# A change to a kernel

A Trainium2 kernel in raw Bass. Each change is traced through the code before it is run; then its result is given, and at the end why.

## The inputs

From the reference program:

~~~python
D_MODEL = 1024
BATCH = 1
SEQ = 256
DEPTH = 2
CTX_LEN = 256
GRID_W = 64
EPS = 1e-6
GLA_HEADS = 4
GLA_DK = 128
GLA_DV = 256
GLA_LR = 16
GLA_TAU = 16.0
GLA_CHUNK = 64
ROPE_BASE = 10000.0
NA_HEADS = 8
NA_HD = 64
WIN_R = 8
WIN_C = 16
N_EXPERTS = 16
N_GROUPS = 4
EXPERTS_PER_GROUP = N_EXPERTS // N_GROUPS
TOP_K = 2
D_FF_EXPERT = 1024
MOE_BLOCK = 128
GLA_QK = GLA_HEADS * GLA_DK
GLA_V = GLA_HEADS * GLA_DV
NA_W = NA_HEADS * NA_HD
IN_SIZES = (GLA_QK, GLA_QK, GLA_V, GLA_V, 2 * GLA_LR, NA_W, NA_W, NA_W, D_MODEL, D_MODEL)
IN_COLS = sum(IN_SIZES)
kernel_name = 'hybrid_gla_natten_moe_prefix_dit'
_drawn_inputs = setup_inputs
def setup_inputs(seed: int = 0) -> dict:
    key = jax.random.key(seed)
    ks = jax.random.split(key, 24)
    D = D_MODEL
    def nrm(k, shape, s):
        return jax.random.normal(k, shape, jnp.float32) * s
    return {
        'x': nrm(ks[0], (BATCH, SEQ, D), 1.0),
        'c': nrm(ks[1], (BATCH, D), 1.0),
        'ctx': nrm(ks[2], (BATCH, CTX_LEN, D), 1.0),
        'c_ctx': nrm(ks[3], (D,), 1.0),
        'w_ada': nrm(ks[4], (DEPTH, D, 6 * D), 0.5 * D ** -0.5),
        'b_ada': nrm(ks[5], (DEPTH, 6 * D), 0.01),
        'norm1_w': 1.0 + nrm(ks[6], (DEPTH, D), 0.05),
        'norm2_w': 1.0 + nrm(ks[7], (DEPTH, D), 0.05),
        'w_in': nrm(ks[8], (DEPTH, D, IN_COLS), D ** -0.5),
        'w_gk_up': nrm(ks[9], (DEPTH, 2, GLA_LR, GLA_QK), GLA_LR ** -0.5),
        'b_gk': nrm(ks[10], (DEPTH, 2, GLA_QK), 0.1),
        'gla_norm_w': 1.0 + nrm(ks[11], (DEPTH, GLA_DV), 0.05),
        'rpb': nrm(ks[12], (DEPTH, NA_HEADS, 2 * WIN_R - 1, 2 * WIN_C - 1), 0.1),
        'w_bo_gla': nrm(ks[13], (DEPTH, GLA_V, D), GLA_V ** -0.5),
        'w_bo_na': nrm(ks[14], (DEPTH, NA_W, D), NA_W ** -0.5),
        'w_out': nrm(ks[15], (DEPTH, D, D), D ** -0.5),
        'w_router': nrm(ks[16], (D, N_EXPERTS), D ** -0.5),
        'b_router': nrm(ks[17], (N_EXPERTS,), 0.01),
        'w1': nrm(ks[18], (DEPTH, N_EXPERTS, D, D_FF_EXPERT), D ** -0.5),
        'w3': nrm(ks[19], (DEPTH, N_EXPERTS, D, D_FF_EXPERT), D ** -0.5),
        'w2': nrm(ks[20], (DEPTH, N_EXPERTS, D_FF_EXPERT, D), D_FF_EXPERT ** -0.5),
        'final_norm_w': 1.0 + nrm(ks[21], (D,), 0.05),
    }
def setup_inputs(seed=0):
    import zlib
    import numpy as np
    out = dict(_drawn_inputs(seed))
    spreads = {}
    factors = {'b_gk': 3.409, 'rpb': 17.163, 'gla_norm_w': 3.23}
    for name, (base, spread) in spreads.items():
        noise = np.random.default_rng([zlib.crc32(name.encode()), seed]).standard_normal(out[name].shape)
        drawn = base * np.exp(spread * noise) if base else spread * noise
        out[name] = __import__('jax').numpy.asarray(drawn.astype(out[name].dtype))
    for name, factor in factors.items():
        out[name] = (out[name] * factor).astype(out[name].dtype)
    return out
~~~

## The kernel

This version passes the check below. Parts that the changes do not touch are left out, as marked.

~~~python
from contextlib import ExitStack
import concourse.bass as bass
import numpy as np
from concourse import mybir
P = 128
D = 1024
KT = D // P
SEQ, CTX = 256, 256
TOK = SEQ + CTX
DEPTH = 2
GRID_W = 64
GROWS = SEQ // GRID_W
EPS = 1e-6
GH, DK, DV, LR = 4, 128, 256, 16
TAU = 16.0
CH = 64
NCH = TOK // CH
NH, HD = 8, 64
WIN_R, WIN_C = 8, 16
NE, NG, EPG = 16, 4, 4
FF = 1024
BLK = 64
MAXB = TOK * 2 // BLK + NE
XROWS = (MAXB + 2) * BLK
RPAD = 128
F32 = mybir.dt.float32
I32 = mybir.dt.int32
ALU = mybir.AluOpType
ACT = mybir.ActivationFunctionType
AX = mybir.AxisListType.X
BIG = 1e30
C_Q, C_K, C_V, C_G, C_LR = 0, 512, 1024, 2048, 3072
C_NQ, C_NK, C_NV, C_GA, C_GB = 3104, 3616, 4128, 4640, 5664
def weight_chunks():
    out = []
    for l in range(DEPTH):
        if l == 0:
            out += [(l, "ada", n) for n in range(4)]
        out += [(l, n, 0) for n in ("nq", "nk", "nv", "lr", "q", "k")] + [(l, "v", 0), (l, "v", 1)]
        out += [(l, "g", 0), (l, "g", 1)]
        for j in range(2):
            out += [(l, n, j) for n in ("ga", "bo", "gb", "bn")]
        out += [(l, "wo", 0), (l, "wo", 1)]
    return out
KIND = {"nq": (True, "act"), "nk": (True, "dve"), "nv": (False, "act"), "q": (False, "dve"), "k": (False, "dve"),
        "v": (False, "act"), "g": (False, "act"), "ga": (True, "act"), "bo": (True, "dve"), "gb": (True, "act"),
        "bn": (True, "dve"), "wo": (True, "dve")}
def q_tiles(l):
    return 4 if l < DEPTH - 1 else 2
def gemm_tiles(l, name):
    if KIND[name][0]:
        return 4
    return q_tiles(l) if name in ("q", "g") else 4
def jobs(l):
    ada = [(0, n) for n in range(4, 12)] + [(1, n) for n in range(4)] if l == 0 else [(1, n) for n in range(4, 12)]
    places = [(n, i) for n in ("nq", "nk", "nv") for i in (1, 3)]
    places += [("q", i) for i in range(gemm_tiles(l, "q"))] + [("k", i) for i in range(2)]
    out = {p: [("ada",) + a] for p, a in zip(places, ada)}
    for i, (al, n) in enumerate(ada[::4]):
        out.setdefault(("k", 1 + i), []).append(("col", al, n // 4))
    return out
def job_number(job):
    l, n = job[1:]
    return (n - 4 if l == 0 else 8 + n), (n - 4 if l == 0 else 8 + n if n < 4 else n - 4)
def bank_users(chunks):
    out = []
    for c, (l, name, n) in enumerate(chunks):
        if name in KIND:
            for i in range(gemm_tiles(l, name)):
                out.append(((c, i), i, KIND[name][1]))
                if n == 0:
                    out += [(job, (i + 2) % 4, "act" if job[0] == "ada" else "dve") for job in jobs(l).get((name, i), [])]
    return out
def bank_tables(chunks):
    count, evac, last, before, number, banks = {"act": 0, "dve": 0}, {}, {}, {}, {}, {}
    for n, (key, bank, e) in enumerate(bank_users(chunks)):
        count[e] += 1
        evac[key], before[key], number[key] = (e, count[e]), last.get(bank), n + 1
        last[bank], banks[key] = key, bank
    return evac, before, number, banks
def build(nc, x, c, ctx, c_ctx, w_ada, b_ada, norm1_w, norm2_w, w_in, w_gk_up, b_gk, gla_norm_w, rpb,
          w_bo_gla, w_bo_na, w_out, w_router, b_router, w1, w3, w2, final_norm_w, consts, out):
    CHUNKS = weight_chunks()
    EVAC, BEFORE, NUMBER, BANK = bank_tables(CHUNKS)
    RING = 2
    with ExitStack() as cm:
        def sb(name, shape, dt=F32):
            return cm.enter_context(nc.sbuf_tensor(name, shape, dt))
        def sem(name):
            return cm.enter_context(nc.semaphore(name))
        U = sb("units", [P, 12, 4096])
        xT = U[:, 0, :].rearrange("p (k t) -> p k t", k=KT)
        hT = U[:, 1, :].rearrange("p (k t) -> p k t", k=KT)
        ring = [U[:, 2 + r, :].rearrange("p (k n) -> p k n", k=8) for r in range(RING)]
        nqT = U[:, 4, 0:2048].rearrange("p (j t) -> p j t", j=4)
        nkT = U[:, 4, 2048:4096].rearrange("p (j t) -> p j t", j=4)
        O = U[:, 4, :].rearrange("p (i n) -> p i n", i=4)
        qk = U[:, 5, :].rearrange("p (a i n) -> p a i n", a=2, i=4)
        qkT = U[:, 6, :].rearrange("p (a h t) -> p a h t", a=2, h=GH)
        V = U[:, 7, :].rearrange("p (i n) -> p i n", i=4)
        gates = U[:, 8, :].rearrange("p (d i n) -> p d i n", d=2, i=4)
        glaT = U[:, 8, :].rearrange("p (k t) -> p k t", k=8)
        Pb = U[:, 9, 0:1024].rearrange("p (b n) -> p b n", b=2)
        PT = U[:, 9, 1024:3072].rearrange("p (b j q) -> p b j q", b=2, j=4)
        rtmp = U[:, 9, 3072:4096].rearrange("p (f n) -> p f n", f=2)
        S = U[:, 9, :].rearrange("p (d s e) -> p d s e", d=2, s=8)
        mT = U[:, 9, :].rearrange("p (k t) -> p k t", k=8)
        nv = U[:, 10, 0:2048].rearrange("p (i n) -> p i n", i=4)
        naT = U[:, 10, 2048:4096].rearrange("p (j t) -> p j t", j=4)
        tmp10 = U[:, 10, 0:2048]
        rt = U[:, 10, 0:1024]
        attP = tmp10[:, 0:512].rearrange("p (d i t) -> p d i t", d=2, i=4)
        attS = tmp10[:, 512:1024].rearrange("p (i t) -> p i t", i=4)
        junk = tmp10[:, 1024:1280]
        sg = tmp10[:, 0:1024].rearrange("p (b n) -> p b n", b=2)
        SG = U[:, 11, :].rearrange("p (a i t) -> p a i t", a=2, i=4)
        zero = U[:, 7, 1536:2560]
        bias = U[:, 11, :].rearrange("p (i h k) -> p i h k", i=2, h=NH)
        gt = U[:, 11, :].rearrange("p (d a t) -> p d a t", d=2, a=4)
        h2n = U[:, 11, :].rearrange("p (i n) -> p i n", i=4)
        xload = U[:, 5, :].rearrange("p (i n) -> p i n", i=4)
        adarow = U[:, 7, 0:1536]
        wada = U[:, 6, :].rearrange("p (k n) -> p k n", k=8)
        W1 = [U[:, 4:6, :].rearrange("p a (k n) -> p (a k) n", k=4), U[:, 8:10, :].rearrange("p a (k n) -> p (a k) n", k=4)]
        W3 = [U[:, 6:8, :].rearrange("p a (k n) -> p (a k) n", k=4), U[:, 10:12, :].rearrange("p a (k n) -> p (a k) n", k=4)]
        W2 = U[:, 2:4, :].rearrange("p a (k n) -> p (a k) n", k=4)
# ... lines 127 to 136 left out
        K = sb("constants", [P, 1361])
        ident = K[:, 0:128]
        ones = K[:, 128:256]
        cum = K[:, 256:768].rearrange("p (d a t) -> p d a t", d=2, a=2)
# ... lines 141 to 155 left out
        wr = sb("router_w", [P, KT, NE])
# ... lines 157 to 163 left out
        blocks = sb("expert_blocks", [P, 2, NE], I32)
        ps = cm.enter_context(nc.psum_tensor("ps", [P, 8, 512], F32))
        rp = nc.dram_tensor("bias_padded", [DEPTH, NH, 15, RPAD], F32, kind="Internal").ap()
        RW = 2 * GROWS - 1
        rx = nc.dram_tensor("bias_copies", [DEPTH, GRID_W, NH, RW, RPAD], F32, kind="Internal").ap()
        xbuf = nc.dram_tensor("dispatched", [XROWS, D], F32, kind="Internal").ap()
        ybuf = nc.dram_tensor("expert_out", [MAXB * BLK, D], F32, kind="Internal").ap()
# ... lines 171 to 188 left out
        s_rpz, s_rx = sem("bias_table_zeroed"), sem("bias_copies_made")
        a_row, a_sb, a_col = sem("ada_rows"), sem("ada_rows_copied"), sem("ada_columns")
        n_sq, n_sum, n_root, n_h, n_sh = (sem("norm_" + n) for n in ("squares", "sums", "root", "scaled", "shifted"))
        lr_ps, lr_sb, lr_tp, lr_T, gz, gl, gd = (sem(n) for n in (
            "lr_products", "lr_copied", "lr_turned", "lrT_copied", "gate_products", "gate_logs", "gates_made"))
        b_m = sem("bias_masked")
        na_sc, na_mx, na_e, na_p, na_tp, na_tc, na_o, na_oc = (sem(n) for n in (
            "na_scores", "na_max", "na_exp", "na_probs", "na_turned", "na_turned_copied", "na_out", "na_out_copied"))
        g_cum, g_exp, g_fac, g_kt, g_ktc, g_att, g_attm, g_ds, g_st, g_o, g_oc = (sem("gla_" + n) for n in (
            "sums", "exps", "factors", "kdecT", "kdec_copied", "att", "att_masked", "delta", "state", "out", "out_copied"))
        g_root, g_gated, g_t, g_tc_act, g_tc_dve = (sem("gla_" + n) for n in (
            "root", "gated", "out_turned", "turned_copied_act", "turned_copied_dve"))
        r_lg, r_aff, r_nat, r_natc, r_sel, r_rank, r_slot = (sem("route_" + n) for n in (
            "logits", "affinities", "turned", "copied", "selection", "ranks", "slots"))
        moe = [{n: sem(f"{n}_{l}") for n in (
            "x_in", "xT_ps", "xT_sb", "g_ps", "u_ps", "silu", "h_sb", "hT_ps", "hT_sb", "y_ps", "y_sb", "y_out",
            "w1_in0", "w1_in1", "w3_in0", "w3_in1", "w2_in", "scattered")} for l in range(DEPTH)]
        AHEAD = {"h_sb": 1, "hT_ps": 1, "y_ps": 1, "y_sb": 1, "y_out": 32}
        s_gather = [sem(f"gathered_{i}") for i in range(4)]
        c_z, c_t = sem("combined"), sem("combined_turned")
        f_t, f_c, s_out = sem("final_turned"), sem("final_copied"), sem("stored")
        STAGES = ("mix", "gla", "gate", "merge", "route", "experts", "combine")
        TOKENS_MET, MODS_MET = 3, 6
        def met_at(l, stage):
            return MODS_MET + 3 * (1 + len(STAGES) * l + STAGES.index(stage))
        def meet(eng, value):
            eng.drain().then_inc(met, 1)
            eng.wait_ge(met, value)
# ... lines 217 to 230 left out
        def chunk_view(cix):
            name, r = CHUNKS[cix][1], ring[cix % RING]
            return r[:, 0:4, :] if name == "bn" else r[:, :, 0:32] if name == "lr" else r
        def chunk_index(l, name, n=0):
            return CHUNKS.index((l, name, n))
        def used(cix):
            l, name, _ = CHUNKS[cix]
            if name in KIND:
                return acc_ready, NUMBER[cix, gemm_tiles(l, name) - 1]
            return s_wused, sum(CHUNKS[k][1] not in KIND for k in range(cix + 1))
        def scan_order(d):
            return [4, 5, 6, 7, 0, 1, 2, 3] if d == 0 else [7, 6, 5, 4, 3, 2, 1, 0]
        def streams(l):
            return [(0, 0, SEQ), (1, SEQ, TOK)][:q_tiles(l) // 2]
        def na_units(l):
            return [(h, s, i) for h in range(NH) for s in range(q_tiles(l) // 2) for i in range(2)]
        NA0 = [0, len(na_units(0))]
        GT0 = [0, GH * q_tiles(0)]
        NH0 = [0, 16, 32, 48, 56]
        QT0 = [0, q_tiles(0)]
        def mix_events(l):
            tiles = [(chunk_index(l, n, j), i) for n, j in (("q", 0), ("k", 0), ("v", 0), ("v", 1))
                     for i in range(gemm_tiles(l, n))]
            steps, ev, t = len(na_units(l)) + 3, [], 0
            for n, tile in enumerate(tiles):
                ev.append(("tile",) + tile)
                if CHUNKS[tile[0]][2] == 0:
                    ev += jobs(l).get((CHUNKS[tile[0]][1], tile[1]), [])
                while t < steps * (n + 1) // len(tiles):
                    ev.append(("na", t, 0))
                    t += 1
            return ev
        ZFILLS = 16 * ((XROWS + MAXB * BLK) // P)
        block = cm.enter_context(nc.Block())
        @block.sync
        def _(sp):
# ... lines 267 to 274 left out
            def load_chunk(cix):
                if cix >= RING:
                    sp.wait_ge(*used(cix - RING))
                sp.dma_start(chunk_view(cix), chunk_source(*CHUNKS[cix])).then_inc(s_w[cix % RING], 16)
            def load_expert(l, e, which, buf, name):
                w = {"w1": w1, "w3": w3, "w2": w2}[which][l]
                src = w[bass.ds(e, 1)].rearrange("a (k p) n -> p (a k) n", p=P)
                sp.dma_start(buf, src).then_inc(moe[l][name], 16)
            for l in range(DEPTH):
# ... lines 284 to 288 left out
                for cix in range(first, chunk_index(l, "wo", 1) + 1):
                    load_chunk(cix)
                    if (l, CHUNKS[cix][1]) == (0, "nq"):
                        sp.dma_start(wr[:], w_router.rearrange("(k p) e -> p k e", p=P)).then_inc(s_rw, 16)
                        sp.dma_start(br[:], b_router.rearrange("(a e) -> a e", a=1).to_broadcast([P, NE])).then_inc(s_rw, 16)
                    if CHUNKS[cix][1] == "gb":
# ... lines 295 to 297 left out
                        else:
                            load_expert(l, 0, "w3", W3[0], "w3_in0")
                    if CHUNKS[cix][1] == "nk":
                        if l == 0:
                            sp.wait_ge(met, TOKENS_MET)
                            sp.wait_ge(s_rx, 32)
                        for r in range(GROWS):
                            for kr in range(GROWS):
                                src = bass.AP(tensor=rx.tensor,
                                              offset=(l * GRID_W * NH * RW + GROWS - 1 - r + kr) * RPAD + GRID_W - 1,
                                              ap=[[NH * RW * RPAD - 1, GRID_W], [RW * RPAD, NH], [1, GRID_W]])
# ... lines 309 to 314 left out
                            sp.dma_start(up[16 * d:16 * d + 16, 512 * d:512 * d + 512], w_gk_up[l, d]).then_inc(s_par, 16)
                        sp.dma_start(up[32:33, :], b_gk[l].rearrange("(a d) n -> a (d n)", a=1)).then_inc(s_par, 16)
                        sp.dma_start(gnw[:], gla_norm_w[l].rearrange("(a e) -> a e", a=1).to_broadcast([P, DV])).then_inc(s_par, 16)
                m = moe[l]
                sp.wait_ge(met, met_at(l, "merge"))
                load_expert(l, 0, "w2", W2, "w2_in")
                load_expert(l, 1, "w1", W1[1], "w1_in1")
                sp.wait_ge(met, met_at(l, "route"))
                sp.wait_ge(m["scattered"], 16 * 2 * q_tiles(l))
                sp.wait_ge(m["xT_ps"], 1)
                load_expert(l, 1, "w3", W3[1], "w3_in1")
                with sp.Fori(0, NE // 2 - 1) as p:
                    b1 = sp.value_load(blocks[0:1, 1, bass.ds(2 * p + 1, 1)], min_val=0, max_val=MAXB)
                    sp.wait_ge(m["y_ps"], b1 + 1)
                    load_expert(l, 2 * p + 1, "w2", W2, "w2_in")
                    load_expert(l, 2 * p + 2, "w1", W1[0], "w1_in0")
                    load_expert(l, 2 * p + 2, "w3", W3[0], "w3_in0")
                    b2 = sp.value_load(blocks[0:1, 1, bass.ds(2 * p + 2, 1)], min_val=0, max_val=MAXB)
                    sp.wait_ge(m["y_ps"], b2 + 1)
                    load_expert(l, 2 * p + 2, "w2", W2, "w2_in")
                    load_expert(l, 2 * p + 3, "w1", W1[1], "w1_in1")
                    load_expert(l, 2 * p + 3, "w3", W3[1], "w3_in1")
                b1 = sp.value_load(blocks[0:1, 1, NE - 1:NE], min_val=0, max_val=MAXB)
                sp.wait_ge(m["y_ps"], b1 + 1)
                load_expert(l, NE - 1, "w2", W2, "w2_in")
            sp.wait_ge(f_c, 2)
            sp.dma_start(out[0].rearrange("(i p) n -> p i n", p=P), fin[:, 0:2, :]).then_inc(s_out, 16)
            sp.wait_ge(s_out, 16)
        @block.tensor
        def _(pe):
            def turn(dst, src, n=P):
                return nc.tensor.transpose(dst, src, ident[0:n, 0:n])
            def gemm_tile(cix, i):
                l, name, n = CHUNKS[cix]
                w, TQ = chunk_view(cix), q_tiles(l) * P
                if i == 0:
                    pe.wait_ge(s_w[cix % RING], 16 * (cix // RING + 1))
# ... lines 352 to 354 left out
                if KIND[name][0]:
                    src = {"bo": glaT, "bn": naT, "wo": mT}.get(name, hT)
                    N = TOK if name == "nk" else TQ
                    kk = 4 if name == "bn" else 8
                    for k in range(kk):
                        if name == "nq" and i == 0:
                            pe.wait_ge(n_sh, NH0[2 * l] + 2 * k + 2)
                        mm = nc.tensor.matmul(ps[:, i, 0:N], w[:, k, i * P:(i + 1) * P], src[:, k, 0:N],
                                              start=(k == 0), stop=(k == kk - 1))
                else:
                    for k in range(8):
                        mm = nc.tensor.matmul(ps[:, i, :], hT[:, k, i * P:(i + 1) * P], w[:, k, :],
                                              start=(k == 0), stop=(k == 7))
                mm.then_inc(acc_ready, 1)
            def modulate(dst, w):
                for k in range(KT):
                    for j in range(4):
                        mm = nc.tensor.matmul(dst[32 * j:32 * j + 32, :], csil[:, k, :], w[:, k, j * P:(j + 1) * P],
                                              start=(k == 0), stop=(k == KT - 1), skip_group_check=True)
                return mm
            def turn_modulations(dst, a0):
                for n in range(4):
                    mm = turn(dst[:, n * P:(n + 1) * P], adarow[:, (a0 + n) * P:(a0 + n + 1) * P])
                return mm
            def mod_job(job):
                bank = BANK[job]
                if BEFORE[job] is not None:
                    e, cnt = EVAC[BEFORE[job]]
                    pe.wait_ge(acc_free[e], cnt)
                if job[0] == "ada":
                    pe.wait_ge(s_ada, 16 * job_number(job)[0] + 16)
                    modulate(ps[:, bank, 0:P], wada).then_inc(acc_ready, 1)
                else:
                    last = ("ada", job[1], 4 * job[2] + 3)
                    pe.wait_ge(acc_free["act"], EVAC[last][1])
                    turn_modulations(ps[:, bank, :], job_number(("ada", job[1], 4 * job[2]))[1]).then_inc(acc_ready, 1)
# ... lines 391 to 471 left out
            def norm_sum(n, T):
                for k in range(KT):
                    pe.wait_ge(n_sq, KT * n + k + 1)
                    mm = nc.tensor.matmul(ps[:, 7, 0:T], ones, hT[:, k, 0:T], start=(k == 0), stop=(k == KT - 1))
                mm.then_inc(n_sum, 1)
            pe.wait_ge(s_const, 16)
            pe.wait_ge(s_vec, 16 * 9)
            turn(ps[:, 0, 0:128], vrow[:, 0, :])
            turn(ps[:, 0, 128:152], vrow[0:24, 1, :], 24).then_inc(v_t, 1)
            pe.wait_ge(s_x, 32)
            for k in range(KT):
# ... lines 483 to 489 left out
            for l in range(DEPTH):
# ... lines 491 to 537 left out
                for a in range(2):
                    T = TQ if a == 0 else TOK
                    pe.wait_ge(acc_free["dve"], EVAC[chunk_index(l, "k"), 3][1])
                    for h in range(GH):
# ... lines 542 to 546 left out
                        for i in range(T // P):
                            mm = turn(ps[:, b, i * P:(i + 1) * P], qk[:, a, i, h * DK:(h + 1) * DK])
                        mm.then_inc(g_t, 1)
                meet(pe, met_at(l, "mix"))
# ... lines 551 to 557 left out
                for k in range(8):
                    if k >= 4:
                        pe.wait_ge((g_tc_act, g_tc_dve)[k % 2], 4 * l + (k - 4) // 2 + 1)
                    for i in range(NQ):
                        mm = turn(ps[:, 4 + k % 4, i * P:(i + 1) * P], O[:, i, k * P:(k + 1) * P])
                    mm.then_inc(g_t, 1)
                meet(pe, met_at(l, "gate"))
                for j in range(2):
                    for name in ("ga", "bo", "gb", "bn"):
                        for i in range(4):
                            gemm_tile(chunk_index(l, name, j), i)
                pe.wait_ge(acc_free["dve"], EVAC[chunk_index(l, "bn", 1), 3][1])
                for n in range(2):
                    for i in range(4):
                        gemm_tile(chunk_index(l, "wo", n), i)
                meet(pe, met_at(l, "merge"))
                norm_sum(2 * l + 1, TQ)
                pe.wait_ge(s_rw, 32)
                pe.wait_ge(n_sh, NH0[2 * l + 2])
                for i in range(NQ):
                    for k in range(KT):
                        mm = nc.tensor.matmul(ps[:, 0, i * NE:(i + 1) * NE], hT[:, k, i * P:(i + 1) * P], wr[:, k, :],
                                              start=(k == 0), stop=(k == KT - 1), skip_group_check=True)
                mm.then_inc(r_lg, 1)
                for i in range(NQ):
                    b = 1 + 2 * (i % 3)
                    if i >= 3:
                        pe.wait_ge(r_natc, QT0[l] + i - 2)
                    for k in range(KT):
                        mm = turn(ps[:, b + k // 4, (k % 4) * P:(k % 4 + 1) * P], hT[:, k, i * P:(i + 1) * P])
                    mm.then_inc(r_nat, 1)
                pe.wait_ge(r_sel, l + 1)
                M = rt[:, 0:NQ * NE]
                for i in range(NQ):
                    for j in range(i + 1):
                        mm = nc.tensor.matmul(ps[:, 7, i * NE:(i + 1) * NE], ones if j < i else strict, M[:, j * NE:(j + 1) * NE],
                                              start=(j == 0), stop=(j == i), skip_group_check=True)
                for j in range(NQ):
                    mm = nc.tensor.matmul(ps[:, 7, 64:64 + NE], ones, M[:, j * NE:(j + 1) * NE],
                                          start=(j == 0), stop=(j == NQ - 1), skip_group_check=True)
                mm.then_inc(r_rank, 1)
                meet(pe, met_at(l, "route"))
                def turn_block(b):
                    pe.wait_ge(m["x_in"], 32 * b + 32)
                    for cc in range(4):
                        mm = turn(ps[:, 0, cc * P:(cc + 1) * P], xblk[:, cc * P:(cc + 1) * P])
                    mm.then_inc(m["xT_ps"], 1)
                def expert_block(b, p, par):
                    pe.wait_ge(m["xT_sb"], b + 1)
                    for bank, w, arrived, done in ((1, W1[par], "w1_in", "g_ps"), (2, W3[par], "w3_in", "u_ps")):
                        pe.wait_ge(m[f"{arrived}{par}"], 16 * p + 16)
                        for k in range(KT):
                            for a in range(2):
                                mm = nc.tensor.matmul(ps[64 * a:64 * a + 64, bank, :], xbT[:, k % 4, k // 4, :],
                                                      w[:, k, a * 512:(a + 1) * 512], start=(k == 0), stop=(k == KT - 1),
                                                      skip_group_check=True)
                        mm.then_inc(m[done], 1)
                    turn_block(b + 1)
                    pe.wait_ge(m["h_sb"], b + 2)
                    for cc in range(4):
                        mm = turn(ps[:, 3, cc * P:(cc + 1) * P], hblk[:, cc * P:(cc + 1) * P])
                    mm.then_inc(m["hT_ps"], 1)
                    pe.wait_ge(m["hT_sb"], b + 1)
                    pe.wait_ge(m["y_sb"], b + 1)
                def expert_out(par):
                    for k in range(KT):
                        for a in range(2):
                            mm = nc.tensor.matmul(ps[64 * a:64 * a + 64, 4, :], hbT[:, k % 4, k // 4, :],
                                                  W2[:, k, a * 512:(a + 1) * 512], start=(k == 0), stop=(k == KT - 1),
                                                  skip_group_check=True)
                    mm.then_inc(m["y_ps"], 1)
# ... lines 629 to 647 left out
            norm_sum(2 * DEPTH, SEQ)
            pe.wait_ge(n_h, NH0[2 * DEPTH] + KT)
            for i in range(2):
                for k in range(KT):
# ... lines 652 to 654 left out
        def _(act):
            own = [0]
            def link(ins):
                own[0] += 1
                ins.then_inc(chain["act"], 1)
                act.wait_ge(chain["act"], own[0])
            def evacuate(cix, i):
                l, name, n = CHUNKS[cix]
                TQ = q_tiles(l) * P
                act.wait_ge(acc_ready, NUMBER[cix, i])
                if name == "nq":
                    ins = nc.scalar.activation(nqT[:, i, 0:TQ], ps[:, i, 0:TQ], ACT.Copy, scale=HD ** -0.5)
                elif name == "nv":
                    ins = nc.scalar.activation(nv[:, i, :], ps[:, i, :], ACT.Copy)
                elif name == "v":
                    if (l, n, i) == (0, 0, 0):
                        act.wait_ge(s_zfill, ZFILLS)
                    ins = nc.scalar.activation(V[:, i, n * 512:(n + 1) * 512], ps[:, i, :], ACT.Copy)
                elif name == "g":
                    t = 2 * QT0[l] + n * q_tiles(l) + i
                    if n * q_tiles(l) + i >= 2:
                        act.wait_ge(g_gated, t - 1)
                    ins = nc.scalar.activation(sg[:, t % 2, :], ps[:, i, :], ACT.Silu)
                else:
                    a = 0 if name == "ga" else 1
                    if n:
                        act.wait_ge(acc_free["dve"], EVAC[chunk_index(l, ("bo", "bn")[a], 0), i][1])
                    ins = nc.scalar.activation(SG[:, a, i, 0:TQ], ps[:, i, 0:TQ], ACT.Sigmoid)
                ins.then_inc(acc_free["act"], 1)
            def load_ada(l, n):
                act.dma_start(wada, w_ada[l][:, n * 512:(n + 1) * 512].rearrange("(k p) n -> p k n", p=P)).then_inc(s_ada, 16)
            def mod_job(l, job):
                act.wait_ge(acc_ready, NUMBER[job])
                place = job_number(job)[1]
                nc.scalar.activation(adarow[:, place * P:(place + 1) * P], ps[:, BANK[job], 0:P], ACT.Copy).then_inc(acc_free["act"], 1)
                todo = [j[0] for j in jobs(l).values() if j[0][0] == "ada"]
                if todo.index(job) + 1 < len(todo):
                    load_ada(*todo[todo.index(job) + 1][1:])
# ... lines 693 to 716 left out
            def norm_root(n, T):
                for k in range(KT):
                    nc.scalar.activation(hT[:, k, 0:T], xT[:, k, 0:T], ACT.Square).then_inc(n_sq, 1)
                act.wait_ge(n_sum, n + 1)
                nc.scalar.activation(tmp10[:, 0:T], ps[:, 7, 0:T], ACT.Sqrt, scale=1.0 / D, bias=epst).then_inc(n_root, 1)
            def norm_shift(n, T, l, row):
                for k in range(KT):
                    for s, a, b in ((0, 0, SEQ), (1, SEQ, TOK)):
                        if a < T:
                            act.wait_ge(n_h, NH0[n] + k * (T // SEQ) + s + 1)
                            nc.scalar.activation(hT[:, k, a:b], hT[:, k, a:b], ACT.Identity,
                                                 bias=mod[:, l, s, row * 8 + k:row * 8 + k + 1]).then_inc(n_sh, 1)
            act.wait_ge(v_c, 1)
            nc.scalar.activation(csil[:, :, 0:2].rearrange("p k s -> p s k"),
# ... lines 731 to 735 left out
            for l in range(DEPTH):
# ... lines 737 to 800 left out
                for k in range(0, 8, 2):
                    act.wait_ge(g_t, 16 * l + 8 + k + 1)
                    nc.scalar.activation(glaT[:, k, 0:TQ], ps[:, 4 + k % 4, 0:TQ], ACT.Copy).then_inc(g_tc_act, 1)
                meet(act, met_at(l, "gate"))
                for j in range(2):
                    for name in ("ga", "gb"):
                        for i in range(4):
                            evacuate(chunk_index(l, name, j), i)
                meet(act, met_at(l, "merge"))
                norm_root(2 * l + 1, TQ)
                norm_shift(2 * l + 1, TQ, l, 3)
                act.wait_ge(r_lg, l + 1)
                nc.scalar.activation(rt[:, 64:64 + NQ * NE], ps[:, 0, 0:NQ * NE], ACT.Sigmoid).then_inc(r_aff, 1)
                for i in range(NQ):
                    act.wait_ge(r_nat, QT0[l] + i + 1)
                    b = 1 + 2 * (i % 3)
                    nc.scalar.activation(h2n[:, i, :], ps[:, b:b + 2, :].rearrange("p b n -> p (b n)"), ACT.Copy).then_inc(r_natc, 1)
                meet(act, met_at(l, "route"))
                with act.Fori(0, NE) as e:
                    b1 = act.value_load(blocks[0:1, 0, bass.ds(e, 1)], min_val=1, max_val=MAXB)
                    b0 = act.value_load(blocks[0:1, 1, bass.ds(e, 1)], min_val=0, max_val=MAXB)
                    with act.Fori(b0, b1) as b:
                        act.wait_ge(m["g_ps"], b + 1)
                        act.wait_ge(m["h_sb"], b + 1)
                        nc.scalar.activation(silu_g, ps[:, 1, :], ACT.Silu).then_inc(m["silu"], 1)
# ... lines 826 to 829 left out
                        for a in range(2):
                            act.dma_start(ybuf[bass.ds(b * BLK, BLK), 512 * a:512 * a + 512], yblk[64 * a:64 * a + 64, :]).then_inc(m["y_out"], 16)
                meet(act, met_at(l, "experts"))
                meet(act, met_at(l, "combine"))
            norm_root(2 * DEPTH, SEQ)
            for i in range(2):
                act.wait_ge(f_t, i + 1)
                nc.scalar.activation(fin[:, i, :], ps[:, 2 * i:2 * i + 2, :].rearrange("p b n -> p (b n)"), ACT.Copy).then_inc(f_c, 1)
        @block.vector
        def _(dve):
            own = [0]
            def link(ins):
                own[0] += 1
                ins.then_inc(chain["dve"], 1)
                dve.wait_ge(chain["dve"], own[0])
            def evacuate(cix, i):
                l, name, n = CHUNKS[cix]
                TQ = q_tiles(l) * P
                dve.wait_ge(acc_ready, NUMBER[cix, i])
                src = ps[:, i, :]
                if name == "nk":
                    ins = nc.vector.tensor_copy(nkT[:, i, :], src)
                elif name in ("q", "k"):
                    dst = qk[:, 0 if name == "q" else 1, i, :]
                    if i >= 2:
                        ins = nc.vector.tensor_copy(dst, src)
                    else:
                        t = rtmp.rearrange("p f (h a u e) -> p f h a u e", h=GH, a=2, u=2)
                        sv = src.rearrange("p (h a u e) -> p h a u e", h=GH, a=2, u=2)
                        dv = dst.rearrange("p (h a u e) -> p h a u e", h=GH, a=2, u=2)
                        for f in range(2):
                            for u in range(2):
                                for a in range(2):
                                    ins = nc.vector.tensor_tensor(t[:, f, :, a, u, :], sv[:, :, a, u, :],
                                                                  rope[:, f, i, a:a + 1, :].to_broadcast([P, GH, 32]), ALU.mult)
                        link(ins)
                        for a in range(2):
                            nc.vector.tensor_tensor(dv[:, :, a, 0, :], t[:, 0, :, a, 0, :], t[:, 1, :, a, 1, :], ALU.subtract)
                            ins = nc.vector.tensor_tensor(dv[:, :, a, 1, :], t[:, 1, :, a, 0, :], t[:, 0, :, a, 1, :], ALU.add)
                elif name == "bo":
                    dve.wait_ge(acc_free["act"], EVAC[chunk_index(l, "ga", n), i][1])
                    ins = nc.vector.tensor_tensor(mT[:, 4 * n + i, 0:TQ], SG[:, 0, i, 0:TQ], src[:, 0:TQ], ALU.mult)
                elif name == "bn":
                    dve.wait_ge(acc_free["act"], EVAC[chunk_index(l, "gb", n), i][1])
                    link(nc.vector.tensor_tensor(SG[:, 1, i, 0:TQ], SG[:, 1, i, 0:TQ], src[:, 0:TQ], ALU.mult))
                    ins = nc.vector.tensor_tensor(mT[:, 4 * n + i, 0:TQ], mT[:, 4 * n + i, 0:TQ], SG[:, 1, i, 0:TQ], ALU.add)
                else:
                    k = 4 * n + i
                    for s, a, b in streams(l):
                        ins = nc.vector.scalar_tensor_tensor(out=xT[:, k, a:b], in0=src[:, a:b],
                                                             scalar=mod[:, l, s, 16 + k:17 + k], in1=xT[:, k, a:b],
                                                             op0=ALU.mult, op1=ALU.add)
                ins.then_inc(acc_free["dve"], 1)
            def na_step(l, t):
                u0, units = NA0[l], na_units(l)
                if t < len(units):
# ... lines 886 to 888 left out
                    if s == 0:
                        link(nc.vector.tensor_tensor(bank[:, 0:SEQ], bank[:, 0:SEQ], bias[:, i, h, :], ALU.add))
                    nc.vector.tensor_reduce(st[:, t % 4, 0:1], bank[:, s * SEQ:TOK], AX, ALU.max, negate=True).then_inc(na_mx, 1)
                if 0 <= t - 1 < len(units):
                    h, s, i = units[t - 1]
# ... lines 894 to 897 left out
            def norm_inverse(n, T):
                dve.wait_ge(n_root, n + 1)
                link(nc.vector.reciprocal(tmp10[:, 512:512 + T], tmp10[:, 0:T]))
            def norm_scale(n, T, scale):
                for k in range(KT):
                    for s, a, b in ((0, 0, SEQ), (1, SEQ, TOK)):
                        if a < T:
                            nc.vector.scalar_tensor_tensor(out=hT[:, k, a:b], in0=xT[:, k, a:b], scalar=scale(s, k),
                                                           in1=tmp10[:, 512 + a:512 + b], op0=ALU.mult,
                                                           op1=ALU.mult).then_inc(n_h, 1)
            def modulations(l, q, bank):
                col = bank.rearrange("p (m s) -> p m s", s=32)
                for s in range(2):
                    ins = nc.vector.tensor_tensor(mod[:, l, s, 16 * q:16 * q + 16], col[:, :, s],
                                                  vcol[:, 64 * l + 16 * q:64 * l + 16 * q + 16], ALU.add)
                return ins
            def scales(l, q):
                if q == 1:
                    return
                w = q // 2
                row = (1, 4)[w] * 8
                for s in range(2):
                    nc.vector.scalar_tensor_tensor(out=s1[:, l, w, s, :], in0=mod[:, l, s, row:row + 8], scalar=1.0,
                                                   in1=vcol[:, 64 * l + 48 + 8 * w:64 * l + 56 + 8 * w],
                                                   op0=ALU.add, op1=ALU.mult)
# ... lines 923 to 930 left out
            for l in range(DEPTH):
# ... lines 932 to 1015 left out
                for k in range(1, 8, 2):
                    dve.wait_ge(g_t, 16 * l + 8 + k + 1)
                    nc.vector.tensor_copy(glaT[:, k, 0:TQ], ps[:, 4 + k % 4, 0:TQ]).then_inc(g_tc_dve, 1)
                meet(dve, met_at(l, "gate"))
                for j in range(2):
                    for name in ("bo", "bn"):
                        for i in range(4):
                            evacuate(chunk_index(l, name, j), i)
                for n in range(2):
                    for i in range(4):
                        evacuate(chunk_index(l, "wo", n), i)
                meet(dve, met_at(l, "merge"))
                norm_inverse(2 * l + 1, TQ)
                norm_scale(2 * l + 1, TQ, lambda s, k: s1[:, l, 1, s, k:k + 1])
                def R(a, n, split=None):
                    v = rt[:, a:a + n]
                    return v if split is None else v.rearrange("p (i e) -> p i e", e=split)
                def over(v, e):
                    return v.rearrange("p (n a) -> p n a", a=1).to_broadcast([P, v.shape[1], e])
                N = NQ * NE
                M, aff, sel = R(0, N, NE), R(64, N, NE), R(128, N, NE)
                dve.wait_ge(s_rw, 32)
                dve.wait_ge(r_aff, l + 1)
                link(nc.vector.tensor_tensor(sel, aff, br[:].rearrange("p (a e) -> p a e", a=1).to_broadcast([P, NQ, NE]), ALU.add))
                s4, pairs = R(128, N, EPG), R(192, NQ * NG * 6, 6)
                nc.vector.tensor_tensor(pairs[:, :, 0:3], s4[:, :, 0:3], s4[:, :, 1:4], ALU.add)
                nc.vector.tensor_tensor(pairs[:, :, 3:5], s4[:, :, 0:2], s4[:, :, 2:4], ALU.add)
                link(nc.vector.tensor_tensor(pairs[:, :, 5:6], s4[:, :, 0:1], s4[:, :, 3:4], ALU.add))
                gsc = R(288, NQ * NG)
                link(nc.vector.tensor_reduce(gsc, pairs, AX, ALU.max))
                def first_max(dst, v, e, top, wt):
                    link(nc.vector.tensor_reduce(top, v, AX, ALU.max))
                    link(nc.vector.tensor_tensor(wt, v, over(top, e), ALU.is_equal))
                    link(nc.vector.tensor_tensor(wt, wt, ramp[:, 16 - e:16].rearrange("p (a e) -> p a e", a=1).to_broadcast([P, NQ, e]), ALU.mult))
                    link(nc.vector.tensor_reduce(top, wt, AX, ALU.max))
                    link(nc.vector.tensor_tensor(dst, wt, over(top, e), ALU.is_equal))
# ... lines 1052 to 1059 left out
                first_max(oh2, sel2, NE, R(624, NQ), R(424, N, NE))
                nc.vector.tensor_tensor(M, oh1, oh2, ALU.add).then_inc(r_sel, 1)
                a1, a2, den = R(768, NQ), R(772, NQ), R(776, NQ)
                for oh, a in ((oh1, a1), (oh2, a2)):
                    link(nc.vector.tensor_tensor(t, oh, aff, ALU.mult))
                    link(nc.vector.tensor_reduce(a, t, AX, ALU.add))
                link(nc.vector.tensor_tensor(den, a1, a2, ALU.add))
                link(nc.vector.reciprocal(den, den))
                nc.vector.tensor_tensor(wsel[:, 0:NQ, 0], a1, den, ALU.mult)
                nc.vector.tensor_tensor(wsel[:, 0:NQ, 1], a2, den, ALU.mult)
                dve.wait_ge(r_rank, l + 1)
                cnt, nbf, inc, base, pos = R(780, NE), R(796, NE), R(812, NE), R(828, NE), R(848, N, NE)
                ci = cnt.bitcast(I32)
# ... lines 1073 to 1082 left out
                for c_, oh in enumerate((oh1, oh2)):
                    link(nc.vector.tensor_tensor(t, oh, pos, ALU.mult))
                    link(nc.vector.tensor_reduce(R(912 + 4 * c_, NQ), t, AX, ALU.add))
                    ins = nc.vector.tensor_copy(slot[:, 0:NQ, c_], R(912 + 4 * c_, NQ))
                ins.then_inc(r_slot, 1)
                meet(dve, met_at(l, "route"))
                dve.wait_ge(m["xT_ps"], 1)
# ... lines 1090 to 1109 left out
                for k in range(KT):
                    dve.wait_ge(c_t, KT * l + k + 1)
                    for s, a, b in streams(l):
                        nc.vector.scalar_tensor_tensor(out=xT[:, k, a:b], in0=ps[:, k, a:b], scalar=mod[:, l, s, 40 + k:41 + k],
# ... lines 1114 to 1118 left out
        def _(pool):
# ... lines 1120 to 1131 left out
            with pool.Fori(0, XROWS // P) as r:
                pool.dma_start(xbuf[bass.ds(r * P, P), :], zero).then_inc(s_zfill, 16)
                pool.wait_ge(s_zfill, 16 * r + 16)
            with pool.Fori(0, MAXB * BLK // P) as r:
                pool.dma_start(ybuf[bass.ds(r * P, P), :], zero).then_inc(s_zfill, 16)
                pool.wait_ge(s_zfill, 16 * r + (16 + 16 * (XROWS // P)))
            pool.wait_ge(s_zfill, ZFILLS)
            for l in range(DEPTH):
                m, NQ = moe[l], q_tiles(l)
                pool.wait_ge(r_slot, l + 1)
                pool.wait_ge(r_natc, QT0[l] + NQ)
                for i in range(NQ):
                    for c_ in range(2):
# ... lines 1145 to 1148 left out
                def load_x(b):
                    for a in range(2):
                        pool.dma_start(xblk[64 * a:64 * a + 64, :], xbuf[bass.ds(b * BLK, BLK), 512 * a:512 * a + 512]).then_inc(m["x_in"], 16)
                load_x(0)
                pool.wait_ge(m["xT_ps"], 1)
# ... lines 1154 to 1172 left out
    same = p // CH == t // CH
# ... lines 1174 to 1199 left out
_INS = ['x', 'c', 'ctx', 'c_ctx', 'w_ada', 'b_ada', 'norm1_w', 'norm2_w', 'w_in', 'w_gk_up', 'b_gk', 'gla_norm_w', 'rpb',
        'w_bo_gla', 'w_bo_na', 'w_out', 'w_router', 'b_router', 'w1', 'w3', 'w2', 'final_norm_w']
def kernel(**inputs):
# ... lines 1203 to 1208 left out
    for name in _INS + ["consts"]:
        a = constants() if name == "consts" else _np.ascontiguousarray(inputs[name])
        arrays[f"in_{name}"] = a
        args.append(nc.dram_tensor(f"in_{name}", a.shape, _mybir.dt.from_np(a.dtype), kind="ExternalInput").ap())
    args.append(nc.dram_tensor("out_0", (1, SEQ, D), _mybir.dt.float32, kind="ExternalOutput").ap())
# ... lines 1214 to 1216 left out
~~~

## The check

Each version is built for the chip and then run in the instruction-level simulator with its race detector on. The run must end, and the outputs must be finite and agree with the reference within bounds. A version can fail by a data race, a semaphore race, a deadlock, NaN or inf, wrong values, a read of memory that it has not written, or a refusal by the build. The simulator fills memory that was never written with NaN and refuses most reads of bytes that still belong to an earlier tile.

## Change 1, to the kernel above

~~~diff
--- before.py
+++ after.py
@@ -109,6 +109,7 @@
         naT = U[:, 10, 2048:4096].rearrange("p (j t) -> p j t", j=4)
         tmp10 = U[:, 10, 0:2048]
         rt = U[:, 10, 0:1024]
+        affT = U[:, 10, 2048:2176]
         attP = tmp10[:, 0:512].rearrange("p (d i t) -> p d i t", d=2, i=4)
         attS = tmp10[:, 512:1024].rearrange("p (i t) -> p i t", i=4)
         junk = tmp10[:, 1024:1280]
@@ -198,8 +199,8 @@
             "sums", "exps", "factors", "kdecT", "kdec_copied", "att", "att_masked", "delta", "state", "out", "out_copied"))
         g_root, g_gated, g_t, g_tc_act, g_tc_dve = (sem("gla_" + n) for n in (
             "root", "gated", "out_turned", "turned_copied_act", "turned_copied_dve"))
-        r_lg, r_aff, r_nat, r_natc, r_sel, r_rank, r_slot = (sem("route_" + n) for n in (
-            "logits", "affinities", "turned", "copied", "selection", "ranks", "slots"))
+        r_lg, r_aff, r_aT, r_nat, r_natc, r_sel, r_rank, r_slot = (sem("route_" + n) for n in (
+            "logits", "affinities", "affinities_turned", "turned", "copied", "selection", "ranks", "slots"))
         moe = [{n: sem(f"{n}_{l}") for n in (
             "x_in", "xT_ps", "xT_sb", "g_ps", "u_ps", "silu", "h_sb", "hT_ps", "hT_sb", "y_ps", "y_sb", "y_out",
             "w1_in0", "w1_in1", "w3_in0", "w3_in1", "w2_in", "scattered")} for l in range(DEPTH)]
@@ -324,17 +325,19 @@
                 sp.wait_ge(m["xT_ps"], 1)
                 load_expert(l, 1, "w3", W3[1], "w3_in1")
                 with sp.Fori(0, NE // 2 - 1) as p:
-                    b1 = sp.value_load(blocks[0:1, 1, bass.ds(2 * p + 1, 1)], min_val=0, max_val=MAXB)
+                    b1 = sp.value_load(blocks[0:1, 1, bass.ds(2 * p + 1, 1)], min_val=1, max_val=MAXB)
+                    sp.wait_ge(m["g_ps"], b1)
+                    load_expert(l, 2 * p + 2, "w1", W1[0], "w1_in0")
                     sp.wait_ge(m["y_ps"], b1 + 1)
                     load_expert(l, 2 * p + 1, "w2", W2, "w2_in")
-                    load_expert(l, 2 * p + 2, "w1", W1[0], "w1_in0")
                     load_expert(l, 2 * p + 2, "w3", W3[0], "w3_in0")
-                    b2 = sp.value_load(blocks[0:1, 1, bass.ds(2 * p + 2, 1)], min_val=0, max_val=MAXB)
+                    b2 = sp.value_load(blocks[0:1, 1, bass.ds(2 * p + 2, 1)], min_val=1, max_val=MAXB)
+                    sp.wait_ge(m["g_ps"], b2)
+                    load_expert(l, 2 * p + 3, "w1", W1[1], "w1_in1")
                     sp.wait_ge(m["y_ps"], b2 + 1)
                     load_expert(l, 2 * p + 2, "w2", W2, "w2_in")
-                    load_expert(l, 2 * p + 3, "w1", W1[1], "w1_in1")
                     load_expert(l, 2 * p + 3, "w3", W3[1], "w3_in1")
-                b1 = sp.value_load(blocks[0:1, 1, NE - 1:NE], min_val=0, max_val=MAXB)
+                b1 = sp.value_load(blocks[0:1, 1, NE - 1:NE], min_val=1, max_val=MAXB)
                 sp.wait_ge(m["y_ps"], b1 + 1)
                 load_expert(l, NE - 1, "w2", W2, "w2_in")
             sp.wait_ge(f_c, 2)
@@ -573,10 +576,10 @@
                 meet(pe, met_at(l, "merge"))
                 norm_sum(2 * l + 1, TQ)
                 pe.wait_ge(s_rw, 32)
-                pe.wait_ge(n_sh, NH0[2 * l + 2])
-                for i in range(NQ):
-                    for k in range(KT):
-                        mm = nc.tensor.matmul(ps[:, 0, i * NE:(i + 1) * NE], hT[:, k, i * P:(i + 1) * P], wr[:, k, :],
+                for k in range(KT):
+                    pe.wait_ge(n_sh, NH0[2 * l + 1] + (k + 1) * (TQ // SEQ))
+                    for i in range(NQ):
+                        mm = nc.tensor.matmul(ps[32 * i:32 * i + NE, 0, 0:P], wr[:, k, :], hT[:, k, i * P:(i + 1) * P],
                                               start=(k == 0), stop=(k == KT - 1), skip_group_check=True)
                 mm.then_inc(r_lg, 1)
                 for i in range(NQ):
@@ -586,6 +589,9 @@
                     for k in range(KT):
                         mm = turn(ps[:, b + k // 4, (k % 4) * P:(k % 4 + 1) * P], hT[:, k, i * P:(i + 1) * P])
                     mm.then_inc(r_nat, 1)
+                    if i == 0:
+                        pe.wait_ge(r_aff, l + 1)
+                        turn(ps[:, 0, P:2 * P], affT).then_inc(r_aT, 1)
                 pe.wait_ge(r_sel, l + 1)
                 M = rt[:, 0:NQ * NE]
                 for i in range(NQ):
@@ -810,7 +816,10 @@
                 norm_root(2 * l + 1, TQ)
                 norm_shift(2 * l + 1, TQ, l, 3)
                 act.wait_ge(r_lg, l + 1)
-                nc.scalar.activation(rt[:, 64:64 + NQ * NE], ps[:, 0, 0:NQ * NE], ACT.Sigmoid).then_inc(r_aff, 1)
+                for i in range(NQ):
+                    g = slice(32 * i, 32 * i + NE)
+                    ins = nc.scalar.activation(affT[g, :], ps[g, 0, 0:P], ACT.Sigmoid)
+                ins.then_inc(r_aff, 1)
                 for i in range(NQ):
                     act.wait_ge(r_nat, QT0[l] + i + 1)
                     b = 1 + 2 * (i % 3)
@@ -1025,6 +1034,7 @@
                     for i in range(4):
                         evacuate(chunk_index(l, "wo", n), i)
                 meet(dve, met_at(l, "merge"))
+                nc.vector.memset(affT, 0.0)
                 norm_inverse(2 * l + 1, TQ)
                 norm_scale(2 * l + 1, TQ, lambda s, k: s1[:, l, 1, s, k:k + 1])
                 def R(a, n, split=None):
@@ -1035,7 +1045,8 @@
                 N = NQ * NE
                 M, aff, sel = R(0, N, NE), R(64, N, NE), R(128, N, NE)
                 dve.wait_ge(s_rw, 32)
-                dve.wait_ge(r_aff, l + 1)
+                dve.wait_ge(r_aT, l + 1)
+                link(nc.vector.tensor_copy(aff, ps[:, 0, P:P + 32 * NQ].rearrange("p (i e) -> p i e", e=32)[:, :, 0:NE]))
                 link(nc.vector.tensor_tensor(sel, aff, br[:].rearrange("p (a e) -> p a e", a=1).to_broadcast([P, NQ, NE]), ALU.add))
                 s4, pairs = R(128, N, EPG), R(192, NQ * NG * 6, 6)
                 nc.vector.tensor_tensor(pairs[:, :, 0:3], s4[:, :, 0:3], s4[:, :, 1:4], ALU.add)
~~~

### Trace

1. Hunks in order.
 - `affT = U[:, 10, 2048:2176]` names 128 columns of unit 10.
 - The new semaphore `r_aT` is added.
 - On sync, each `w1` reload moves ahead of the `y_ps` wait, behind `wait_ge(m["g_ps"], b1)` or `b2`. Three `min_val` values go from 0 to 1.
 - PE logits swap operands. The output is `ps[32*i:32*i+NE, 0, 0:P]`, with k outermost and a per-k `n_sh` wait.
 - PE turns `affT` into `ps[:, 0, P:2*P]` after the first `r_nat`, then increments `r_aT`.
 - ScalarE writes sigmoids to `affT` in groups of 16 partitions.
 - VectorE memsets `affT` after the merge meeting.
 - VectorE waits on `r_aT` and copies PSUM into `aff`.

2. Who else holds the bytes of `affT`? `naT` starts at the same column 2048, and `W3[1]` covers units 10 and 11. `naT` is last read by the `bn` GEMMs, which PE issues before `meet(pe, met_at(l, "merge"))`. The memset follows `meet(dve, met_at(l, "merge"))`. `W3[1]` is loaded only after `sp.wait_ge(met, met_at(l, "route"))`, and PE's turn of `affT` precedes its route meeting. `W1[1]`, loaded right after merge, is units 8 and 9. `rt` ends at column 1024, and the norm scratch ends at 512+512=1024. Nothing overlaps while `affT` is live.

3. Is every row of `affT` written before the 128-row turn? Sigmoids fill rows 0-15, 32-47, 64-79 and 96-111 at l=0, and only 0-15 and 32-47 at l=1. The other rows come from `nc.vector.memset(affT, 0.0)`, run afresh in each layer, so no NaN and no leftover expert weight enters the transpose.

4. The memset carries no increment; is it ordered before ScalarE's writes and PE's read? VectorE is a strict FIFO. After the memset come `link(nc.vector.reciprocal(...))` and the `norm_scale` instructions that raise `n_h`. `norm_shift` waits on `n_h` and raises `n_sh`; PE waits on `n_sh`, then raises `r_lg`; ScalarE waits on `r_lg` before it touches `affT`. `r_aff` then leads to PE. The chain covers both accesses.

5. `n_sh` values, with `NH0 = [0, 16, 32, 48, 56]`. For l=0, TQ//SEQ=2: k=0 waits 18, k=3 waits 24, k=7 waits 32. `norm_shift` raises it twice per k from 16, so 18 means both halves of k=0. For l=1 the factor is 1 and the base is 48: k=0 waits 49, k=4 waits 53, k=7 waits 56. The full count is reached before the `r_nat` turns read all of `hT`. ScalarE meanwhile writes only higher k slices.

6. Are the interleaved accumulations safe in bank 0? Per k the groups i=0..3 write partitions 0-15, 32-47, 64-79 and 96-111. Each has `start=(k == 0)` in its own quadrant. The Trainium skill's PSUM page says a first matmul clears the bank only over the quadrants it writes, and that groups in different quadrants are independent. All use the full row range and differ by column tile, which that page allows in one bank. Shapes: `wr[:, k, :]` is 128x16 and the moving operand is 128x128, giving 16x128. Output starts 0, 32, 64 and 96 are legal.

7. Bank 0 across engines. The last `wo` evacuation of bank 0 precedes the merge meeting. ScalarE reads bank 0 after `r_lg`, raised by the final matmul (k=7, i=NQ-1); matmuls complete in order, so all groups are finished. PE writes columns 128:256 only after `r_aff`, attached to the last sigmoid of a FIFO engine. VectorE reads after `r_aT`. The other turns use banks 1-6 and the ranks use bank 7. PE's next write of bank 0 is `turn_block`, past the route meeting that VectorE joins after its copy. No two engines meet there.

8. Could the added PE wait stall? PE raises `r_lg`, then `r_nat` for i=0, then waits `r_aff >= l + 1`. ScalarE needs only `r_lg` for the sigmoids, and waits on `r_nat` afterwards. VectorE waits `r_aT` after its `n_h` increments and before `r_sel`. At i=3 PE waits `r_natc` for the i=0 copy, which ScalarE can do. No cycle forms.

9. Values after the turn. Row 32i+e of `affT` is expert e for token t of tile i, so `ps[t, 0, 128+32i+e]` holds it. The copy takes 32·NQ columns, splits them by 32 and keeps 0:16, giving [128, NQ, 16], the shape of `aff`. The copy has one PSUM source and an SBUF destination, and `link` orders the following add. The `aff` bytes (rt 64:128) lie inside the norm's root scratch, but the linked reciprocal has already read that. PE reads only `M`, rt 0:64.

10. The early `w1` load. `AHEAD` seeds `y_ps` by 1 but has no `g_ps`, so `y_ps >= b1 + 1` and `g_ps >= b1` both count b1 blocks. `blocks[.,1,e]` is expert e's start, as ScalarE's `Fori(b0, b1)` shows. At p=0, b1 is the start of expert 1; `g_ps >= b1` means expert 0's last product through `W1[0]` has completed, since `g_ps` rides its last matmul. Expert 2 then enters `W1[0]`. Next, `g_ps >= b2` frees `W1[1]` of expert 1 for expert 3. At p=3 expert 8 replaces 6 and 9 replaces 7; at p=6 expert 14 replaces 12 and 15 replaces 13. `W3` and `W2` keep the stronger wait.

11. Could that wait hang? `g_ps` for expert 2p's later blocks needs `W1[0]`, `W3[0]` and `W2` of 2p, all issued in the previous trip or before the loop. The `w1_in0` load of 2p+2 is issued after a product that waited on the load of 2p, so one transfer is in flight per semaphore, if each expert has a block.

12. Is `min_val=1` true? ScalarE already loads the end `blocks[0:1, 0, e]` with `min_val=1` for e=0. The starts read here are for experts 1-15, each at least expert 0's end. The lines that compute `blocks` and the loop around PE's `expert_block` are left out, so nonempty experts rest on that printed bound.

13. Weighing. No fault was found. The riskiest new access is the `w1` DMA into a buffer PE has just used, closed by `mm.then_inc(m[done], 1)` with `sp.wait_ge(m["g_ps"], b1)`. Next is the full-height read of `affT`, closed by the memset and the `n_h` chain. The forecast is a pass; the residual doubt lies in the hidden block computation.

Verdict before the run: it passes the check (chance of passing: 88 in 100).

### Result

The version passed the check.

## Why change 1 passed

A near version failed with a data race:

~~~text
PsumBankConflict: PSUM bank conflict (core 0): PE WRITE(ps) and the earlier PE WRITE(ps) both use PSUM bank 0, partitions 0-31, and nothing orders them: the earlier instruction is PE instruction #1735 and engine PE is only synchronized with PE instructions through #1726. PSUM collision: two Tensor Engine matmuls from different row tiles (stationary operands at SBUF partitions 0 and 32, tiling mode 32x128) write the same PSUM bank quadrant (partitions 0-127 and 0-127) without ordering. The PE array runs different row tiles of one tiling mode concurrently; on trn2 this is NRT error 1004 (PSUM_COLLISION) at 4 or more fp32 columns per matmul and silently wrong sums at 1-2 columns.
[cut]
~~~

From that version to this one:

~~~diff
--- before.py
+++ after.py
@@ -110,4 +110,5 @@
         tmp10 = U[:, 10, 0:2048]
         rt = U[:, 10, 0:1024]
+        affT = U[:, 10, 2048:2176]
         attP = tmp10[:, 0:512].rearrange("p (d i t) -> p d i t", d=2, i=4)
         attS = tmp10[:, 512:1024].rearrange("p (i t) -> p i t", i=4)
@@ -591,8 +592,5 @@
                     if i == 0:
                         pe.wait_ge(r_aff, l + 1)
-                        for j in range(NQ):
-                            mm = nc.tensor.transpose(ps[:, 0, 128 + j * NE:128 + (j + 1) * NE], rt[32 * j:32 * j + NE, 896:1024],
-                                                     ident[32 * j:32 * j + NE, 32 * j:32 * j + NE])
-                        mm.then_inc(r_aT, 1)
+                        turn(ps[:, 0, P:2 * P], affT).then_inc(r_aT, 1)
                 pe.wait_ge(r_sel, l + 1)
                 M = rt[:, 0:NQ * NE]
@@ -821,5 +819,5 @@
                 for i in range(NQ):
                     g = slice(32 * i, 32 * i + NE)
-                    ins = nc.scalar.activation(rt[g, 896:1024], ps[g, 0, 0:P], ACT.Sigmoid)
+                    ins = nc.scalar.activation(affT[g, :], ps[g, 0, 0:P], ACT.Sigmoid)
                 ins.then_inc(r_aff, 1)
                 for i in range(NQ):
@@ -1037,4 +1035,5 @@
                         evacuate(chunk_index(l, "wo", n), i)
                 meet(dve, met_at(l, "merge"))
+                nc.vector.memset(affT, 0.0)
                 norm_inverse(2 * l + 1, TQ)
                 norm_scale(2 * l + 1, TQ, lambda s, k: s1[:, l, 1, s, k:k + 1])
@@ -1048,5 +1047,5 @@
                 dve.wait_ge(s_rw, 32)
                 dve.wait_ge(r_aT, l + 1)
-                link(nc.vector.tensor_copy(R(64, N), ps[:, 0, 128:128 + N]))
+                link(nc.vector.tensor_copy(aff, ps[:, 0, P:P + 32 * NQ].rearrange("p (i e) -> p i e", e=32)[:, :, 0:NE]))
                 link(nc.vector.tensor_tensor(sel, aff, br[:].rearrange("p (a e) -> p a e", a=1).to_broadcast([P, NQ, NE]), ALU.add))
                 s4, pairs = R(128, N, EPG), R(192, NQ * NG * 6, 6)
~~~

The easiest place to break is the turn of the affinities into bank 0. The sigmoids sit at partitions 0, 32, 64 and 96. The near version turned each group alone: `rt[32 * j:32 * j + NE, 896:1024]` gives 16-row operands starting at different row tiles. Every such transpose writes partitions 0-127 of bank 0. The message names stationary operands at partitions 0 and 32 in mode 32x128; the pair is likely j=0 and j=1. Different column offsets do not help. The rule is in the message and on the PSUM skill page: TensorE writes from different row tiles of one tiling mode into one bank and quadrant need ordering.

`turn(ps[:, 0, P:2 * P], affT)` is one 128-row transpose, so there is no second row tile in the group. It reads the unused rows too, which `nc.vector.memset(affT, 0.0)` fills; the `n_h`, `n_sh`, `r_lg` chain puts that memset before ScalarE and PE. The copy takes 0:16 of each 32 columns, matching the gaps.

The new logits matmuls also share bank 0, but each contracts all 128 rows and writes its own quadrant, so they are column tiles, which the page allows.

On a chip. No chip run of this version is shown, and a pass in the simulator leaves that open.

The trace in hindsight. The forecast was right. Steps 4, 6 and 9 decide it: memset ordered, logits in separate quadrants, columns matched. No step asks about row tiles for the turn of `affT`, the risk the near run exposes; step 7 treats only different engines meeting in bank 0. Step 12 is false in "nonempty experts rest on that printed bound": `min_val=1` on `blocks[0:1, 0, ...]` bounds each end, so it shows only that expert 0 has a block; later experts could share an end. Steps 10 to 12 lean on the left-out lines that fill `blocks` and loop `expert_block`. The result settles the early `w1` load for the test's routing only; nothing printed shows whether that routing left an expert empty.

To carry over. When small groups at partitions 0, 32, 64 and 96 are transposed into one PSUM bank, check whether the operands are separate row tiles writing the same quadrants; if one full-height transpose is used, check that every row whose output column is read later is written first.
